# A change to a kernel

A Trainium2 kernel in Tile. Each change is traced through the code before it is run; then its result is given, and at the end why.

## The inputs

From the reference program:

~~~python
D_MODEL = 1024
BATCH = 1
SEQ = 1024
DEPTH = 1
CHUNK = 64
Q_BLOCK = 128
MIX = D_MODEL
W_LRU = MIX // 2
LRU_BLOCKS = 8
LRU_BW = W_LRU // LRU_BLOCKS
LRU_C = 8.0
CONV_A = 4
SB_HEADS = 4
SB_DH = MIX // 4 // SB_HEADS
SB_W = SB_HEADS * SB_DH
DF_HEADS = 4
DF_DV = MIX // 4 // DF_HEADS
DF_DQK = DF_DV // 2
DF_W = DF_HEADS * DF_DV
D_FF = ((8 * D_MODEL // 3 + 255) // 256) * 256
CONV_FF = 3
EPS = 1e-6
IN_SIZES = [W_LRU, W_LRU, SB_W, SB_W, SB_W, DF_W, DF_W, DF_W]
P_IN = sum(IN_SIZES)
kernel_name = 'hybrid_rglru_stickbreak_diffattn_convffn'
_drawn_inputs = setup_inputs
def setup_inputs(seed: int = 0) -> dict:
    key = jax.random.key(seed)
    ks = jax.random.split(key, 24)
    f32 = jnp.float32
    def nrm(k, shape, fan_in):
        return jax.random.normal(k, shape, f32) * (fan_in ** -0.5)
    def gain(k, shape):
        return 1.0 + 0.02 * jax.random.normal(k, shape, f32)
    def small(k, shape):
        return 0.01 * jax.random.normal(k, shape, f32)
    a_c = jax.random.uniform(ks[8], (DEPTH, W_LRU), f32, minval=0.9, maxval=0.999)
    a_base = a_c ** (1.0 / LRU_C)
    return {
        'x': jax.random.normal(ks[0], (BATCH, SEQ, D_MODEL), f32),
        'norm1_g': gain(ks[1], (DEPTH, D_MODEL)),
        'w_in': nrm(ks[2], (DEPTH, D_MODEL, P_IN), D_MODEL),
        'conv_a_w': nrm(ks[3], (DEPTH, CONV_A, W_LRU), CONV_A),
        'conv_a_b': small(ks[4], (DEPTH, W_LRU)),
        'w_rgate': nrm(ks[5], (DEPTH, LRU_BLOCKS, LRU_BW, LRU_BW), LRU_BW),
        'b_rgate': small(ks[6], (DEPTH, W_LRU)),
        'w_igate': nrm(ks[7], (DEPTH, LRU_BLOCKS, LRU_BW, LRU_BW), LRU_BW),
        'b_igate': small(ks[9], (DEPTH, W_LRU)),
        'lru_lambda': jnp.log(a_base) - jnp.log1p(-a_base),
        'lam_q1': 0.1 * jax.random.normal(ks[10], (DEPTH, DF_DQK), f32),
        'lam_k1': 0.1 * jax.random.normal(ks[11], (DEPTH, DF_DQK), f32),
        'lam_q2': 0.1 * jax.random.normal(ks[12], (DEPTH, DF_DQK), f32),
        'lam_k2': 0.1 * jax.random.normal(ks[13], (DEPTH, DF_DQK), f32),
        'subln_g': gain(ks[14], (DEPTH, DF_DV)),
        'w_out': nrm(ks[15], (DEPTH, MIX, D_MODEL), MIX),
        'norm2_g': gain(ks[16], (DEPTH, D_MODEL)),
        'w_ff_up': nrm(ks[17], (DEPTH, D_MODEL, 2 * D_FF), D_MODEL),
        'conv_ff_w': nrm(ks[18], (DEPTH, CONV_FF, 2 * D_FF), CONV_FF),
        'conv_ff_b': small(ks[19], (DEPTH, 2 * D_FF)),
        'w_ff_down': nrm(ks[20], (DEPTH, D_FF, D_MODEL), D_FF),
        'final_g': gain(ks[21], (D_MODEL,)),
    }
def setup_inputs(seed=0):
    import zlib
    import numpy as np
    out = dict(_drawn_inputs(seed))
    spreads = {}
    factors = {'norm1_g': 2.986,
     'b_rgate': 31.432,
     'b_igate': 30.299,
     'lam_q2': 200.0,
     'subln_g': 26.122,
     'norm2_g': 4.36,
     'conv_ff_b': 23.028,
     'final_g': 20.753,
     'conv_a_b': 3.01}
    for name, (base, spread) in spreads.items():
        noise = np.random.default_rng([zlib.crc32(name.encode()), seed]).standard_normal(out[name].shape)
        drawn = base * np.exp(spread * noise) if base else spread * noise
        out[name] = __import__('jax').numpy.asarray(drawn.astype(out[name].dtype))
    for name, factor in factors.items():
        out[name] = (out[name] * factor).astype(out[name].dtype)
    return out
~~~

## The kernel

This version passes the check below.

~~~python
from contextlib import ExitStack, contextmanager
import concourse.bass as bass
import concourse.tile as tile
from concourse import bass_utils, mybir
from concourse.masks import make_identity
from concourse._compat import with_exitstack
F32 = mybir.dt.float32
F32R = mybir.dt.float32r
I32 = mybir.dt.int32
AF = mybir.ActivationFunctionType
ALU = mybir.AluOpType
PSUM = bass.MemoryType.PSUM
DRAM = bass.MemoryType.DRAM
P = 128
S = 1024
D = 1024
KT = D // P
HALF = 512
EPS = 1e-6
D_FF = 2816
NF = D_FF // P
LRU_C = 8.0
DF_SCALE = 32.0 ** -0.5
SB_SCALE = 64.0 ** -0.5
SLOPES = [2.0 ** (-2.0 * (h + 1)) for h in range(4)]
NEG = -1.0e30
LAM_INIT = 0.8 - 0.6 * 1.0
RSQRT_SEED = 0x5F3759DF
LATE = 0
CHORE = 0
FILL_0 = 8.0
FILL_D = 2.6
FILL_S = 2.6
@with_exitstack
def hybrid_trunk(ctx: ExitStack, tc: tile.TileContext, x, norm1_g, w_in, conv_a_w, conv_a_b,
                 w_rgate, b_rgate, w_igate, b_igate, lru_lambda, lam_q1, lam_k1, lam_q2, lam_k2,
                 subln_g, w_out, norm2_g, w_ff_up, conv_ff_w, conv_ff_b, w_ff_down, final_g, out):
    nc = tc.nc
    V, A, G, T = nc.vector, nc.scalar, nc.gpsimd, nc.tensor
    const = ctx.enter_context(tc.tile_pool(name="const", bufs=1))
    small = ctx.enter_context(tc.tile_pool(name="small", bufs=4))
    big = ctx.enter_context(tc.tile_pool(name="big", bufs=6))
    wst = ctx.enter_context(tc.tile_pool(name="wst", bufs=2))
    dram = ctx.enter_context(tc.tile_pool(name="dram", bufs=1, space=DRAM))
    ps2 = ctx.enter_context(tc.tile_pool(name="ps2", bufs=2, space=PSUM))
    bc = ExitStack()
    ps1 = bc.enter_context(tc.tile_pool(name="ps1", bufs=1, space=PSUM))
    def b16(name, shape=(P, 8, HALF)):
        return big.tile(list(shape), F32R, tag="b16", name=name)
    def two_banks(name):
        return ps2.tile([P, S], F32, tag="two", name=name)
    def bank_t(name):
        return ps1.tile([P, HALF], F32, tag="tp", name=name, bufs=2)
    jobs = []
    job_no = {}
    dma_done = [0]
    split_done = [0]
    parts = {}
    raws = {}
    def add_cols(name, w2d, c0):
        job_no[name] = len(jobs)
        jobs.append((name, w2d[:, c0:c0 + P].rearrange("(k p) c -> p k c", p=P), True, None))
    def add_row(name, w2d, k, dst=None):
        job_no[name] = len(jobs)
        jobs.append((name, w2d[k * P:(k + 1) * P, :], False, dst))
    def load_to(n):
        while dma_done[0] < min(n, len(jobs)):
            name, src, cols, _ = jobs[dma_done[0]]
            shape = [P, 8, P] if cols else [P, D]
            raw = wst.tile(shape, F32, tag="wraw", name=f"raw_{name}")
            nc.sync.dma_start(raw, src)
            raws[dma_done[0]] = raw
            dma_done[0] += 1
    def split_to(n):
        load_to(n)
        while split_done[0] < min(n, len(jobs)):
            i = split_done[0]
            name, src, cols, dst = jobs[i]
            shape = [P, 8, P] if cols else [P, D]
            if dst is None:
                hi = wst.tile(shape, F32R, tag="whi", name=f"hi_{name}")
                lo = wst.tile(shape, F32R, tag="wlo", name=f"lo_{name}")
            else:
                hi, lo = dst()
            raw = raws.pop(i)
            A.copy(hi, raw)
            V.tensor_tensor(lo, raw, hi, ALU.subtract)
            parts[name] = (hi, lo)
            split_done[0] += 1
    def weights(name):
        n = job_no[name]
        split_to(n + 1)
        load_to(n + 2)
        return parts.pop(name)
    def ahead(name, more=1):
        n = job_no[name]
        split_to(n + 1 + more)
        load_to(n + 3)
    FT = {}
    for p in range(2):
        FT[f"dk{p}"], FT[f"dq{p}"], FT[f"dv{p}"] = 2048 + P * p, 1792 + P * p, 2304 + P * p
        FT[f"sk{p}"], FT[f"sq{p}"], FT[f"sv{p}"] = 1280 + P * p, 1024 + P * p, 1536 + P * p
    for c in range(4):
        FT[f"xa{c}"], FT[f"ya{c}"] = P * c, 512 + P * c
    first = ["xa0", "ya0", "dk0", "dq0", "dv0"]
    later = ["dk1", "dq1", "dv1", "sk0", "sq0", "sv0", "xa1", "ya1", "sk1", "sq1", "sv1", "xa2",
             "ya2", "xa3", "ya3"]
    for nm in first + later:
        add_cols(nm, w_in[0], FT[nm])
    STREAM = [6, 0, 1, 7]
    KEEP = [4, 2, 3, 5]
    kept = {}
    keep_dst = {}
    for grp in range(4):
        for kt in STREAM:
            add_row(f"wo{grp}_{kt}", w_out[0], kt)
        if grp == 0:
            for kt in KEEP:
                add_row(f"wo{grp}_{kt}", w_out[0], kt, lambda kt=kt: keep_dst["f"](kt))
    NG = NF // 2
    dws = {}
    def down_dst(f):
        g, q = f // 2, f % 2
        if q == 0:
            dws[g] = b16(f"dw_{g}", (P, 2, 2, D))
        return dws[g][:, q, 0, :], dws[g][:, q, 1, :]
    for g in range(NG + 1):
        if g < NG:
            for f in (2 * g, 2 * g + 1):
                add_cols(f"u{f}", w_ff_up[0], f * P)
                add_cols(f"u{NF + f}", w_ff_up[0], (NF + f) * P)
        if g > 0:
            for f in (2 * g - 2, 2 * g - 1):
                add_row(f"wd{f}", w_ff_down[0], f, lambda f=f: down_dst(f))
    ident = const.tile([P, P], F32, name="ident")
    make_identity(nc, ident)
    zero = const.tile([P, P], F32, name="zero")
    bones = const.tile([P, P], F32, name="bones")
    pcol = const.tile([P, 32], F32, name="pcol")
    fcol = const.tile([P, 4 * 44], F32, name="fcol")
    gsub = const.tile([P, 1], F32, name="gsub")
    nlam = const.tile([P, 1], F32, name="nlam")
    spc = const.tile([P, 8], F32, name="spc")
    dfs = const.tile([P, 2], F32, name="dfs")
    caw = lambda k, c: pcol[:, 4 * k + c:4 * k + c + 1]
    cab = lambda c: pcol[:, 16 + c:17 + c]
    brg = lambda c: pcol[:, 20 + c:21 + c]
    big_b = lambda c: pcol[:, 24 + c:25 + c]
    ffw = lambda k, f: fcol[:, 44 * k + f:44 * k + f + 1]
    ffb = lambda f: fcol[:, 132 + f:133 + f]
    def rsqrt_col(ss, scale):
        v = small.tile([P, 1], F32, tag="rv", name="rv")
        y = small.tile([P, 1], F32, tag="ry", name="ry")
        q = small.tile([P, 1], F32, tag="rq", name="rq")
        V.tensor_scalar(v, ss, scale, EPS, ALU.mult, ALU.add)
        A.activation(y, v, AF.Sqrt)
        V.reciprocal(y, y)
        V.scalar_tensor_tensor(q, y, y, v, ALU.mult, ALU.mult)
        V.tensor_scalar(q, q, -0.5, 1.5, ALU.mult, ALU.add)
        V.tensor_tensor(y, y, q, ALU.mult)
        return y
    def rsqrt_bits(ss, n, scale):
        v = small.tile([P, n], F32, tag="bv", name="bv", bufs=2)
        y = small.tile([P, n], F32, tag="by", name="by", bufs=2)
        q = small.tile([P, n], F32, tag="bq", name="bq", bufs=2)
        V.tensor_scalar(v, ss, scale, EPS, ALU.mult, ALU.add)
        V.tensor_scalar(q.bitcast(I32), v.bitcast(I32), 1, None, ALU.logical_shift_right)
        V.tensor_scalar(y.bitcast(I32), q.bitcast(I32), -1, RSQRT_SEED, ALU.mult, ALU.add)
        for _ in range(3):
            V.tensor_tensor(q, y, y, ALU.mult)
            V.tensor_tensor(q, q, v, ALU.mult)
            V.tensor_scalar(q, q, -0.5, 1.5, ALU.mult, ALU.add)
            V.tensor_tensor(y, y, q, ALU.mult)
        return y
    def transpose_split(hn, hh, hl, t):
        q = (t % 4) * P
        for j in range(2):
            ps = bank_t(f"tp_{t}_{j}").rearrange("p (a b) -> p a b", a=4)
            for k in range(4):
                T.transpose(out=ps[:, k, :], in_=hn[:, (4 * j + k) * P:(4 * j + k + 1) * P], identity=ident)
            h = hh[:, 4 * j:4 * j + 4, q:q + P]
            A.copy(h, ps)
            V.tensor_tensor(hl[:, 4 * j:4 * j + 4, q:q + P], ps, h, ALU.subtract)
    def normed(xt, gb, hn, t):
        ss = small.tile([P, 1], F32, tag="ss", name="ss")
        A.activation(hn, xt, AF.Square, accum_out=ss)
        r = rsqrt_col(ss, 1.0 / D)
        V.scalar_tensor_tensor(hn, xt, r, gb, ALU.mult, ALU.mult)
    @contextmanager
    def later_by(n):
        tc.cur_priority += n
        yield
        tc.cur_priority -= n
    qk_dram = {}
    mix_dram = {}
    att_stack = ExitStack()
    att = att_stack.enter_context(tc.tile_pool(name="att", bufs=1))
    def at4(name):
        return att.tile([P, S + 8], F32, tag="at", name=name, bufs=5)
    def lr(name):
        return att.tile([P, S + 8], F32, tag="lr", name=name, bufs=5)
    def c2(name, dt=F32R):
        return att.tile([P, HALF], dt, tag="c2", name=name, bufs=8)
    gb1 = att.tile([P, S], F32, tag="o", name="gb1")
    xts = []
    for t in range(8):
        xt = (lr if t < 5 else at4)(f"x1_{t}")[:, 0:D]
        nc.sync.dma_start(xt, x[0, t * P:(t + 1) * P, :])
        if t == 0:
            nc.sync.dma_start(gb1, norm1_g.broadcast_to([P, D]))
        if t == 3:
            load_to(1)
        if t == 5:
            load_to(2)
        xts.append(xt)
    hTh = [b16("hTh0"), b16("hTh1")]
    hTl = [b16("hTl0"), b16("hTl1")]
    def mm3(ps, hi, lo, k, h, cs):
        T.matmul(ps, lhsT=hi[:, k, :], rhs=hTh[h][:, k, cs], start=(k == 0), stop=False)
        T.matmul(ps, lhsT=hi[:, k, :], rhs=hTl[h][:, k, cs], start=False, stop=False)
        T.matmul(ps, lhsT=lo[:, k, :], rhs=hTh[h][:, k, cs], start=False, stop=(k == KT - 1))
    def setup():
        G.memset(zero, 0.0)
        G.memset(bones, 0.0)
        G.memset(bones[0:64, 0:64], 1.0)
        G.memset(bones[64:128, 64:128], 1.0)
        for h in range(4):
            G.memset(dfs[64 * (h % 2):64 * (h % 2) + 64, h // 2:h // 2 + 1], DF_SCALE / SLOPES[h])
        prow = c2("prow", F32)[0:32, 0:P]
        r0 = 0
        for t, n in ((conv_a_w, 16), (conv_a_b, 4), (b_rgate, 4), (b_igate, 4), (lru_lambda, 4)):
            flat = t.rearrange("a b c -> (a b c)") if len(t.shape) == 3 else t.rearrange("a b -> (a b)")
            nc.sync.dma_start(prow[r0:r0 + n, :], flat.rearrange("(r p) -> r p", p=P))
            r0 += n
        pt = bank_t("pt")
        T.transpose(out=pt[:, 0:32], in_=prow, identity=ident[0:32, 0:32])
        V.tensor_copy(pcol, pt[:, 0:32])
        for hh in range(2):
            nc.sync.dma_start(gsub[64 * hh:64 * hh + 64, :], subln_g.rearrange("a d -> d a"))
        V.tensor_scalar(gsub, gsub, 1.0 - LAM_INIT, None, ALU.mult)
        wk = c2("wk", F32)
        lq = wk[:, 0:128].rearrange("p (a b) -> p a b", a=4)
        for j, t in enumerate((lam_q1, lam_k1, lam_q2, lam_k2)):
            nc.sync.dma_start(lq[:, j, :], t.broadcast_to([P, 32]))
        lprod = wk[:, 128:192].rearrange("p (a b) -> p a b", a=2)
        ls = wk[:, 192:194]
        V.tensor_tensor(lprod, lq[:, 0::2, :], lq[:, 1::2, :], ALU.mult)
        V.tensor_reduce(ls, lprod, mybir.AxisListType.X, ALU.add)
        A.activation(ls, ls, AF.Exp)
        V.tensor_tensor(nlam, ls[:, 1:2], ls[:, 0:1], ALU.subtract)
        V.tensor_scalar(nlam, nlam, -LAM_INIT, None, ALU.add)
        lam = pcol[:, 28:32]
        nl, ab, z, z2, po = (wk[:, 200 + 8 * j:204 + 8 * j] for j in range(5))
        V.tensor_scalar(nl, lam, -1.0, None, ALU.mult)
        V.tensor_tensor(ab, lam, nl, ALU.min)
        A.activation(ab, ab, AF.Exp)
        V.tensor_scalar(z, ab, 2.0, None, ALU.add)
        V.reciprocal(z, z)
        V.tensor_tensor(z, z, ab, ALU.mult)
        V.tensor_tensor(z2, z, z, ALU.mult)
        V.memset(po, 1.0 / 15.0)
        for n in (13, 11, 9, 7, 5, 3, 1):
            V.tensor_tensor(po, po, z2, ALU.mult)
            V.tensor_scalar(po, po, 1.0 / n, None, ALU.add)
        V.tensor_tensor(po, po, z, ALU.mult)
        V.tensor_scalar(po, po, 2.0, None, ALU.mult)
        V.tensor_scalar(nl, nl, 0.0, None, ALU.max)
        V.tensor_tensor(po, po, nl, ALU.add)
        V.tensor_scalar(spc[:, 0:4], po, -LRU_C, None, ALU.mult)
        V.tensor_scalar(spc[:, 4:8], po, LRU_C, None, ALU.mult)
    def setup_ff():
        cfw = conv_ff_w.rearrange("a b (r p) -> (a b r) p", p=P)
        cfb = conv_ff_b.rearrange("a (r p) -> (a r) p", p=P)
        for j in range(2):
            frow = c2(f"frow{j}", F32)[0:88, 0:P]
            if j == 0:
                nc.sync.dma_start(frow, cfw[0:88])
            else:
                nc.sync.dma_start(frow[0:44], cfw[88:132])
                nc.sync.dma_start(frow[44:88], cfb)
            pf = bank_t(f"pf{j}")
            T.transpose(out=pf[:, 0:88], in_=frow, identity=ident[0:88, 0:88])
            V.tensor_copy(fcol[:, 88 * j:88 * j + 88], pf[:, 0:88])
    tab = att.tile([P, S], F32, name="tab")
    def setup_tab():
        tabi = at4("tabi")[:, 0:S].bitcast(I32)
        G.iota(tabi, pattern=[[-1, S]], base=896, channel_multiplier=1)
        V.tensor_copy(tab, tabi)
        V.scalar_tensor_tensor(tab, tab, -1.0, tab, ALU.mult, ALU.min)
        G.memset(tab[0:64, S - 64:S], NEG)
    def spill(key, n, scale):
        feats = P // n
        dt = dram.tile([n, 2, feats, S], F32, name=f"d_{key}")
        qk_dram[key] = dt
        def consume(h, ps):
            cs = slice(h * HALF, (h + 1) * HALF)
            hi = c2(f"sh_{key}_{h}")
            lo = c2(f"sl_{key}_{h}")
            src = ps
            if scale is not None:
                src = c2(f"sf_{key}_{h}", F32)
                A.activation(src, ps, AF.Identity, scale=scale)
            A.copy(hi, src)
            V.tensor_tensor(lo, src, hi, ALU.subtract)
            nc.sync.dma_start(dt[:, 0, :, cs], hi.bitcast(F32))
            nc.sync.dma_start(dt[:, 1, :, cs], lo.bitcast(F32))
        return consume
    vts = {}
    def values(key):
        def consume(h, ps):
            if h == 0:
                vts[key] = att.tile([P, 8, 2, 2, 64], F32R, tag="vt", name=f"v_{key}", bufs=2)
            vt = vts[key]
            sf = c2(f"vf_{key}_{h}", F32)
            A.copy(sf, ps)
            tp = bank_t(f"vp_{key}_{h}")
            tpv = tp.rearrange("p (a b c) -> p a b c", a=4, b=2)
            for tb in range(4):
                T.transpose(out=tp[:, tb * P:(tb + 1) * P], in_=sf[:, tb * P:(tb + 1) * P], identity=ident)
            hi = vt[:, 4 * h:4 * h + 4, :, 0, :]
            A.copy(hi, tpv)
            V.tensor_tensor(vt[:, 4 * h:4 * h + 4, :, 1, :], tpv, hi, ALU.subtract)
        return consume
    lru = {}
    chores = []
    def chore(n=1):
        for _ in range(n):
            if not chores:
                return
            with later_by(CHORE):
                if next(chores[0], "end") == "end":
                    chores.pop(0)
    def branch_x(c):
        def consume(h, ps):
            if h == 0:
                chore(1000)
                lru[c] = {"xa": lr(f"xa_{c}")}
                G.memset(lru[c]["xa"][:, 0:3], 0.0)
            A.copy(lru[c]["xa"][:, 3 + h * HALF:3 + (h + 1) * HALF], ps)
            if h == 1:
                chores.append(recur_gates(c))
        return consume
    def branch_y(c):
        def consume(h, ps):
            if h == 0:
                lru[c]["ya"] = lr(f"ya_{c}")
            A.copy(lru[c]["ya"][:, h * HALF:(h + 1) * HALF], ps)
            if h == 1:
                chores.append(recur_scan(c))
        return consume
    def recur_gates(c):
        st = lru[c]
        xa = st["xa"]
        xc = lr(f"xc_{c}")[:, 0:S]
        A.activation(xc, xa[:, 3:3 + S], AF.Identity, bias=cab(c), scale=caw(3, c))
        yield
        for k in (2, 1, 0):
            V.scalar_tensor_tensor(xc, xa[:, k:k + S], caw(k, c), xc, ALU.mult, ALU.add)
            yield
        wg = []
        for nm, w in (("r", w_rgate), ("i", w_igate)):
            raw = c2(f"g{nm}_{c}", F32)
            G.memset(raw[:, 0:P], 0.0)
            for b in range(2):
                nc.sync.dma_start(raw[64 * b:64 * b + 64, 64 * b:64 * b + 64], w[0, 2 * c + b])
            gh = att.tile([P, P], F32R, tag="gw", name=f"gh{nm}_{c}", bufs=4)
            gl = att.tile([P, P], F32R, tag="gw", name=f"gl{nm}_{c}", bufs=4)
            V.tensor_copy(gh, raw[:, 0:P])
            V.tensor_tensor(gl, raw[:, 0:P], gh, ALU.subtract)
            wg.append((gh, gl))
        st["r"] = lr(f"r_{c}")[:, 0:S]
        st["i"] = lr(f"i_{c}")[:, 0:S]
        for h in range(2):
            cs = slice(h * HALF, (h + 1) * HALF)
            xh = c2(f"xh_{c}_{h}")
            xl = c2(f"xl_{c}_{h}")
            A.copy(xh, xc[:, cs])
            V.tensor_tensor(xl, xc[:, cs], xh, ALU.subtract)
            for nm, (gh, gl), b in (("r", wg[0], brg(c)), ("i", wg[1], big_b(c))):
                gp = bank_t(f"gp{nm}_{c}_{h}")
                T.matmul(gp, lhsT=gh, rhs=xh, start=True, stop=False)
                T.matmul(gp, lhsT=gh, rhs=xl, start=False, stop=False)
                T.matmul(gp, lhsT=gl, rhs=xh, start=False, stop=True)
                A.activation(st[nm][:, cs], gp, AF.Sigmoid, bias=b)
            yield
        V.tensor_tensor(st["i"], st["i"], xc, ALU.mult)
        yield
    def recur_scan(c):
        st = lru[c]
        r, i, ya = st["r"], st["i"], st["ya"][:, 0:S]
        a = lr(f"a_{c}")[:, 0:S]
        th = lr(f"th_{c}")[:, 0:S]
        A.activation(a, r, AF.Exp, scale=spc[:, c:c + 1])
        A.activation(th, r, AF.Tanh, scale=spc[:, 4 + c:5 + c])
        yield
        V.tensor_tensor(r, a, a, ALU.mult)
        V.scalar_tensor_tensor(th, r, 1.0, th, ALU.add, ALU.mult)
        yield
        A.activation(th, th, AF.Sqrt)
        A.activation(ya, ya, AF.Gelu_apprx_tanh)
        yield
        V.tensor_tensor(i, i, th, ALU.mult)
        yield
        V.tensor_tensor_scan(th, a, i, 0.0, ALU.mult, ALU.add)
        yield
        V.tensor_tensor(th, th, ya, ALU.mult)
        yield
        store_mixed(c, th, f"a{c}")
        lru.pop(c)
    def store_mixed(kt, o, name):
        md = dram.tile([2, P, S], F32, name=f"m_{kt}")
        mix_dram[kt] = md
        for h in range(2):
            cs = slice(h * HALF, (h + 1) * HALF)
            hi = c2(f"mh_{name}_{h}")
            lo = c2(f"ml_{name}_{h}")
            A.copy(hi, o[:, cs])
            V.tensor_tensor(lo, o[:, cs], hi, ALU.subtract)
            nc.gpsimd.dma_start(md[0, :, cs], hi.bitcast(F32))
            nc.gpsimd.dma_start(md[1, :, cs], lo.bitcast(F32))
    consumers = {}
    for p in range(2):
        consumers[f"dk{p}"] = spill(f"dk{p}", 4, None)
        consumers[f"dq{p}"] = spill(f"dq{p}", 4, dfs[:, p:p + 1])
        consumers[f"dv{p}"] = values(f"dv{p}")
        consumers[f"sk{p}"] = spill(f"sk{p}", 2, None)
        consumers[f"sq{p}"] = spill(f"sq{p}", 2, None)
        consumers[f"sv{p}"] = values(f"sv{p}")
    for c in range(4):
        consumers[f"xa{c}"] = branch_x(c)
        consumers[f"ya{c}"] = branch_y(c)
    def project(name, early=False):
        hi, lo = weights(name)
        for h in range(2):
            if early:
                ps = two_banks(f"pj_{name}_{h}")[:, 0:HALF]
            else:
                ps = ps1.tile([P, HALF], F32, tag="pj", name=f"pj_{name}_{h}")
            for k in range(KT):
                mm3(ps, hi, lo, k, h, slice(0, HALF))
                if h == 0 and k == 5:
                    ahead(name)
                if k == KT - 1:
                    consumers[name](h, ps)
                yield
    done = set(first)
    def all_projections():
        for nm in later:
            yield from project(nm)
            done.add(nm)
    filler = all_projections()
    debt = [0.0]
    PIECE = 0.65
    def fill(us):
        debt[0] += us
        while debt[0] > 0:
            debt[0] -= PIECE
            with later_by(LATE):
                if next(filler, "end") == "end":
                    debt[0] = 0.0
                    return
    def need(*names):
        while not all(n in done for n in names):
            if next(filler, "end") == "end":
                return
    hn1 = {}
    def norm1(t):
        hn1[t] = at4(f"hn1_{t}")[:, 0:D]
        normed(xts[t], gb1, hn1[t], t)
    norm1(0)
    for t in range(8):
        if t < 7:
            norm1(t + 1)
        transpose_split(hn1[t], hTh[t // 4], hTl[t // 4], t)
    for n, nm in enumerate(first):
        for _ in project(nm, early=True):
            pass
        if n == 0:
            setup()
        if n == 1:
            setup_tab()
    with later_by(LATE):
        setup_ff()
    def scores(ps, W, mms):
        Wr = (W + 255) // 256 * 256
        for c0 in range(0, Wr, 512):
            n = min(512, Wr - c0)
            for m, (l, r) in enumerate(mms):
                T.matmul(ps[:, c0:c0 + n], lhsT=l, rhs=r[:, c0:c0 + n], start=(m == 0), stop=(m == len(mms) - 1))
    stacks = {}
    def load_stack(kind, h):
        p, hh = h // 2, h % 2
        st = b16(f"st_{kind}{h}", (P, 4, S))
        stacks[kind, h] = st
        dqt, dkt = qk_dram[f"{kind}q{p}"], qk_dram[f"{kind}k{p}"]
        if kind == "d":
            for sub in range(2):
                e = 2 * hh + sub
                nc.sync.dma_start(st[:, 2 * sub, :].bitcast(F32),
                                  dqt[e:e + 1].rearrange("a h p t -> a (h p) t").broadcast_to([2, 64, S]))
                for hl in range(2):
                    nc.sync.dma_start(st[64 * hl:64 * hl + 64, 2 * sub + 1, :].bitcast(F32),
                                      dkt[e:e + 1, hl].broadcast_to([2, 32, S]))
        else:
            nc.sync.dma_start(st[:, 0, :].bitcast(F32), dqt[hh:hh + 1].rearrange("a h p t -> (a h p) t"))
            for hl in range(2):
                nc.sync.dma_start(st[:, 1 + hl, :].bitcast(F32), dkt[hh:hh + 1, hl].broadcast_to([2, 64, S]))
    def part_a(kind, h, i, n):
        W = P * (i + 1)
        st = stacks[kind, h]
        if kind == "d":
            mx = small.tile([P, 2], F32, tag="mx", name=f"mx_{h}_{i}")
            sm = small.tile([P, 2], F32, tag="sm", name=f"sm_{h}_{i}")
            es = []
            for sub in range(2):
                ps = two_banks(f"sd_{h}_{i}_{sub}")
                scores(ps, W, [(st[:, 2 * sub, i * P:(i + 1) * P], st[:, 2 * sub + 1, :])])
                e = at4(f"e_{h}_{i}_{sub}")
                V.tensor_tensor_reduce(e[:, 0:W], ps[:, 0:W], tab[:, S - W:S], SLOPES[h], 3.0 * NEG,
                                       ALU.add, ALU.max, mx[:, sub:sub + 1])
                V.tensor_scalar(mx[:, sub:sub + 1], mx[:, sub:sub + 1], -1.0, None, ALU.mult)
                A.activation(e[:, 0:W], e[:, 0:W], AF.Exp, bias=mx[:, sub:sub + 1], accum_out=sm[:, sub:sub + 1])
                es.append(e)
                if sub == 0:
                    yield
            held[n] = (es, sm)
            return
        ps = two_banks(f"ss_{h}_{i}")
        q = st[:, 0, i * P:(i + 1) * P]
        scores(ps, W, [(q, st[:, 1, :]), (q, st[:, 2, :])])
        gam = at4(f"gam_{h}_{i}")
        bet = at4(f"bet_{h}_{i}")
        A.activation(gam[:, 0:W], ps[:, 0:W], AF.Sigmoid, scale=-SB_SCALE)
        A.activation(bet[:, 0:W], ps[:, 0:W], AF.Sigmoid, scale=SB_SCALE)
        for t, fv in ((gam, 1.0), (bet, 0.0)):
            G.affine_select(out=t[:, W - P:W], in_=t[:, W - P:W], pattern=[[-1, P]],
                            compare_op=ALU.is_ge, fill=fv, base=-1, channel_multiplier=1)
        G.memset(gam[:, W:W + 1], 1.0)
        held[n] = (gam, bet)
        yield
    def part_b(kind, h, i, held):
        W = P * (i + 1)
        if kind == "d":
            es, sm = held
            V.reciprocal(sm, sm)
            V.tensor_tensor(sm[:, 1:2], sm[:, 1:2], nlam, ALU.mult)
            V.tensor_scalar(es[1][:, 0:W], es[1][:, 0:W], sm[:, 1:2], None, ALU.mult)
            V.scalar_tensor_tensor(es[0][:, 0:W], es[0][:, 0:W], sm[:, 0:1], es[1][:, 0:W], ALU.mult, ALU.add)
            return es[0]
        gam, bet = held
        V.tensor_tensor_scan(gam[:, 0:W][:, ::-1], gam[:, 0:W][:, ::-1], gam[:, 0:W][:, ::-1],
                             1.0, ALU.mult, ALU.bypass)
        V.tensor_tensor(bet[:, 0:W], bet[:, 0:W], gam[:, 1:W + 1], ALU.mult)
        return bet
    def weighted(ptiles, vt, hh, j, o, name):
        av = ps1.tile([P, 256], F32, tag="av", name=f"av_{name}")
        held = None
        def gather(c, hi, lo):
            for kb in range(2):
                vv = vt[:, 2 * c + kb, hh, :, :].rearrange("p a b -> p (a b)")
                T.matmul(av, lhsT=vv, rhs=hi[:, kb, :], start=(c == 0 and kb == 0), stop=False)
                T.matmul(av, lhsT=vv, rhs=lo[:, kb, :], start=False, stop=(c == j and kb == 1))
        for c in range(j + 1):
            tp = bank_t(f"pt_{name}_{c}").rearrange("p (a b c) -> p a b c", a=2, b=2)
            for kb in range(2):
                for qi in range(2):
                    src = zero if (c == j and kb == 1 and qi == 0) else \
                        ptiles[qi][:, (2 * c + kb) * P:(2 * c + kb + 1) * P]
                    T.transpose(out=tp[:, kb, qi, :], in_=src, identity=ident)
            hi = c2(f"ph_{name}_{c}").rearrange("p (a b) -> p a b", a=2)
            lo = c2(f"pl_{name}_{c}").rearrange("p (a b) -> p a b", a=2)
            tpv = tp.rearrange("p a b c -> p a (b c)")
            A.copy(hi, tpv)
            V.tensor_tensor(lo, tpv, hi, ALU.subtract)
            if held is not None:
                gather(*held)
            held = (c, hi, lo)
            yield
        yield
        gather(*held)
        mine = slice(64 * hh, 64 * hh + 64)
        other = slice(64 - 64 * hh, 128 - 64 * hh)
        sh = c2(f"sh_{name}", F32)
        A.copy(sh[mine, 0:256], av[other])
        V.tensor_tensor(o[mine, 256 * j:256 * j + 256], av[mine], sh[mine, 0:256], ALU.add)
    def sub_norm(p, o):
        ss = bank_t(f"ssq_{p}")
        for c in range(2):
            cs = slice(c * HALF, (c + 1) * HALF)
            sq = c2(f"sq_{p}_{c}", F32)
            A.activation(sq, o[:, cs], AF.Square)
            for b in range(4):
                q = 4 * c + b
                T.matmul(ss[:, 2 * q:2 * q + 2], lhsT=sq[:, b * P:(b + 1) * P], rhs=bones[:, 0:65:64],
                         start=True, stop=True)
        y = rsqrt_bits(ss[:, 0:16], 16, 1.0 / 64)
        yield
        for c in range(2):
            cs = slice(c * HALF, (c + 1) * HALF)
            bc_ = c2(f"bc_{p}_{c}", F32)
            V.tensor_copy(bc_.rearrange("p (q h d) -> p q h d", q=4, h=2),
                          y[:, 8 * c:8 * c + 8].rearrange("p (q h) -> p q h", h=2).unsqueeze(3)
                          .broadcast_to([P, 4, 2, 64]))
            ps = bank_t(f"rb_{p}_{c}")
            for b in range(4):
                T.transpose(out=ps[:, b * P:(b + 1) * P], in_=bc_[:, b * P:(b + 1) * P], identity=ident)
            V.scalar_tensor_tensor(o[:, cs], o[:, cs], gsub, ps, ALU.mult, ALU.mult)
            yield
        store_mixed(6 + p, o, f"d{p}")
    heads = [("d", h) for h in range(4)] + [("s", h) for h in range(4)]
    tiles = [(kind, h, i) for kind, h in heads for i in range(8)]
    outs = {}
    mixed = {}
    late = []
    def load_mixed():
        for g in range(2):
            mixed[g] = (b16(f"mh{g}"), b16(f"ml{g}"))
        for g in range(2):
            for kt in STREAM + KEEP[:-1]:
                if kt in mix_dram:
                    load_mixed_tile(g, kt)
                else:
                    late.append(kt)
    def load_mixed_tile(g, kt):
        mh, ml = mixed[g]
        cs = slice(g * HALF, (g + 1) * HALF)
        nc.sync.dma_start(mh[:, kt, :].bitcast(F32), mix_dram[kt][0, :, cs])
        nc.sync.dma_start(ml[:, kt, :].bitcast(F32), mix_dram[kt][1, :, cs])
    def finish(kind, h, j):
        p = h // 2
        if (kind, h) == ("s", 3):
            cs = slice(256 * j, 256 * j + 256)
            mh, ml = mixed[j // 2]
            ms = slice((j % 2) * 256, (j % 2) * 256 + 256)
            A.copy(mh[:, 5, ms], outs[kind, p][:, cs])
            V.tensor_tensor(ml[:, 5, ms], outs[kind, p][:, cs], mh[:, 5, ms], ALU.subtract)
        elif j == 3 and h % 2 == 1:
            if kind == "d":
                extra.append(sub_norm(p, outs[kind, p]))
            else:
                store_mixed(4 + p, outs[kind, p], f"s{p}")
    load_stack("d", 0)
    load_stack("d", 1)
    held = {}
    probs = {}
    pending = None
    extra = []
    def drain(gen):
        for _ in gen:
            pass
    def tile_a(n):
        if n >= len(tiles):
            return
        kind, h, i = tiles[n]
        yield from part_a(kind, h, i, n)
    fill(FILL_0)
    drain(tile_a(0))
    for n, (kind, h, i) in enumerate(tiles):
        p, hh, j = h // 2, h % 2, i // 2
        if n + 1 < len(tiles):
            k2, h2, i2 = tiles[n + 1]
            if i2 == 0:
                need(f"{k2}k{h2 // 2}", f"{k2}q{h2 // 2}", f"{k2}v{h2 // 2}")
                if (k2, h2) not in stacks:
                    load_stack(k2, h2)
            if i2 == 4:
                hn_ = heads.index((k2, h2)) + 1
                if hn_ < 8 and heads[hn_] not in stacks:
                    k3, h3 = heads[hn_]
                    need(f"{k3}k{h3 // 2}", f"{k3}q{h3 // 2}")
                    load_stack(k3, h3)
        if (kind, h, i) == ("s", 3, 2):
            need(*later)
            chore(1000)
            load_mixed()
        if i == 0 and hh == 0:
            outs[kind, p] = None
        pieces = []
        if pending is not None:
            gen, fin_args, nst = pending
            if i % 2 == 0:
                pieces += [gen] * ((nst + 1) // 2)
            else:
                pieces += [gen] * (nst // 2 + 1)
        if extra:
            pieces = [extra[0]] * 4 + pieces
        nxt = tile_a(n + 1)
        sched = []
        k = len(pieces)
        sched += pieces[:k // 2] + ["b"] + [nxt] + pieces[k // 2:] + [nxt, nxt]
        r = (FILL_D if kind == "d" else FILL_S) * (0.5 + 0.5 * (i + 1) / 4.5) / len(sched)
        chore(2)
        for pc_ in sched:
            if pc_ == "b":
                probs[i % 2] = part_b(kind, h, i, held.pop(n))
            elif next(pc_, "end") == "end":
                if extra and pc_ is extra[0]:
                    extra.pop(0)
                continue
            fill(r)
        if i % 2 == 1:
            if pending is not None:
                gen, fin_args, _ = pending
                drain(gen)
                finish(*fin_args)
            if outs[kind, p] is None:
                outs[kind, p] = att.tile([P, S], F32, tag="o", name=f"o_{kind}{p}")
            pending = (weighted([probs[0], probs[1]], vts[f"{kind}v{p}"], hh, j, outs[kind, p], f"{kind}{h}_{j}"),
                       (kind, h, j), j + 2)
    while next(filler, "end") != "end":
        pass
    gen, fin_args, _ = pending
    drain(gen)
    finish(*fin_args)
    for g in range(2):
        for kt in STREAM + KEEP[:-1]:
            if kt in late:
                load_mixed_tile(g, kt)
    att_stack.close()
    fin = ctx.enter_context(tc.tile_pool(name="fin", bufs=1))
    acc = [fin.tile([P, D], F32, name=f"acc_{t}") for t in range(8)]
    tmp_stack = ExitStack()
    tmp = tmp_stack.enter_context(tc.tile_pool(name="tmpc", bufs=1))
    keep_dst["f"] = lambda kt: (tmp.tile([P, D], F32R, name=f"kh_{kt}"), tmp.tile([P, D], F32R, name=f"kl_{kt}"))
    gb2 = tmp.tile([P, D], F32, name="gb2")
    nc.sync.dma_start(gb2, norm2_g.broadcast_to([P, D]))
    h2h, h2l = [None, None], [None, None]
    hns = {}
    def norm2(t):
        hn = tmp.tile([P, D], F32, tag="hn", name=f"hn2_{t}", bufs=2)
        normed(acc[t], gb2, hn, t)
        hns[t] = hn
    def norm2_t(t):
        if t % 4 == 0:
            h2h[t // 4], h2l[t // 4] = b16(f"h2h{t // 4}"), b16(f"h2l{t // 4}")
        transpose_split(hns.pop(t), h2h[t // 4], h2l[t // 4], t)
    for grp in range(4):
        toks = (2 * grp, 2 * grp + 1)
        pss = {t: two_banks(f"oc_{t}") for t in toks}
        for ki, kt in enumerate(STREAM + KEEP):
            if kt in kept:
                hi, lo = kept[kt]
            else:
                nm = f"wo{grp}_{kt}"
                hi, lo = weights(nm)
                ahead(nm)
                if kt in KEEP:
                    kept[kt] = (hi, lo)
            for t in toks:
                mh, ml = mixed[t // 4]
                tsl = slice((t % 4) * P, (t % 4 + 1) * P)
                for n in range(2):
                    ns = slice(n * HALF, (n + 1) * HALF)
                    T.matmul(pss[t][:, ns], lhsT=mh[:, kt, tsl], rhs=hi[:, ns], start=(ki == 0), stop=False)
                    T.matmul(pss[t][:, ns], lhsT=mh[:, kt, tsl], rhs=lo[:, ns], start=False, stop=False)
                    T.matmul(pss[t][:, ns], lhsT=ml[:, kt, tsl], rhs=hi[:, ns], start=False, stop=(ki == 7))
            if ki == 1:
                for t in toks:
                    nc.sync.dma_start(acc[t], x[0, t * P:(t + 1) * P, :])
            if ki == 3 and grp > 0:
                for t in (2 * grp - 2, 2 * grp - 1):
                    norm2_t(t)
        for t in toks:
            V.tensor_tensor(acc[t], acc[t], pss[t], ALU.add)
            norm2(t)
    def up_half(ps, hi, lo, h):
        for k in range(KT):
            hs = slice(h * HALF, (h + 1) * HALF)
            T.matmul(ps[:, hs], lhsT=hi[:, k, :], rhs=h2h[h][:, k, :], start=(k == 0), stop=False)
            T.matmul(ps[:, hs], lhsT=hi[:, k, :], rhs=h2l[h][:, k, :], start=False, stop=False)
            T.matmul(ps[:, hs], lhsT=lo[:, k, :], rhs=h2h[h][:, k, :], start=False, stop=(k == KT - 1))
    wa = weights("u0")
    pa = two_banks("up_0")
    up_half(pa, *wa, 0)
    ahead("u0")
    wb = weights(f"u{NF}")
    pb_ = two_banks(f"up_{NF}")
    up_half(pb_, *wb, 0)
    for t in (6, 7):
        norm2_t(t)
    up_half(pa, *wa, 1)
    up_half(pb_, *wb, 1)
    ahead(f"u{NF}")
    tmp_stack.close()
    bc.close()
    ff = ctx.enter_context(tc.tile_pool(name="ff", bufs=1))
    psd = ctx.enter_context(tc.tile_pool(name="psd", bufs=2, space=PSUM))
    early = {0: pa, NF: pb_}
    def up(f):
        if f in early:
            ps = early.pop(f)
        else:
            hi, lo = weights(f"u{f}")
            ps = two_banks(f"up_{f}")
            up_half(ps, hi, lo, 0)
            ahead(f"u{f}", 2 if (f >= NF and f % 2 == 1 and f > NF + 1) else 1)
            up_half(ps, hi, lo, 1)
        cv = ff.tile([P, S], F32, tag="cv", name=f"cv_{f}", bufs=4)
        A.activation(cv, ps, AF.Identity, bias=ffb(f), scale=ffw(2, f))
        for k in (1, 0):
            d = 2 - k
            V.scalar_tensor_tensor(cv[:, d:], ps[:, 0:S - d], ffw(k, f), cv[:, d:], ALU.mult, ALU.add)
        return cv
    def gated(f):
        ga = up(f)
        A.activation(ga, ga, AF.Silu)
        va = up(NF + f)
        V.tensor_tensor(va, va, ga, ALU.mult)
        gh = ff.tile([P, S], F32R, tag="g", name=f"gh_{f}", bufs=6)
        gl = ff.tile([P, S], F32R, tag="g", name=f"gl_{f}", bufs=6)
        A.copy(gh, va)
        V.tensor_tensor(gl, va, gh, ALU.subtract)
        return gh, gl
    gfin = ff.tile([P, D], F32, name="gfin")
    nc.sync.dma_start(gfin, final_g.rearrange("(a d) -> a d", a=1).broadcast_to([P, D]))
    def down(g, gs, last):
        for q in range(2):
            weights(f"wd{2 * g + q}")
        dw = dws.pop(g)
        for t in range(8):
            ts_ = slice(t * P, (t + 1) * P)
            ps = psd.tile([P, D], F32, tag="dn", name=f"dn_{g}_{t}")
            for n in range(2):
                ns = slice(n * HALF, (n + 1) * HALF)
                for q in range(2):
                    gh, gl = gs[q]
                    T.matmul(ps[:, ns], lhsT=gh[:, ts_], rhs=dw[:, q, 0, ns], start=(q == 0), stop=False)
                    T.matmul(ps[:, ns], lhsT=gh[:, ts_], rhs=dw[:, q, 1, ns], start=False, stop=False)
                    T.matmul(ps[:, ns], lhsT=gl[:, ts_], rhs=dw[:, q, 0, ns], start=False, stop=(q == 1))
            V.tensor_tensor(acc[t], acc[t], ps, ALU.add)
            if t == 4 and not last:
                ahead(f"wd{2 * g + 1}")
            if last:
                ss = small.tile([P, 1], F32, tag="ss", name="ss")
                o = ff.tile([P, D], F32, tag="cv", name=f"o_{t}", bufs=4)
                A.activation(o, acc[t], AF.Square, accum_out=ss)
                r = rsqrt_col(ss, 1.0 / D)
                V.scalar_tensor_tensor(o, acc[t], r, gfin, ALU.mult, ALU.mult)
                nc.sync.dma_start(out[0, t * P:(t + 1) * P, :], o)
    prev = None
    for g in range(NG):
        gs = [gated(f) for f in (2 * g, 2 * g + 1)]
        if prev is not None:
            down(*prev, False)
        prev = (g, gs)
    down(*prev, True)
_INS = ['x', 'norm1_g', 'w_in', 'conv_a_w', 'conv_a_b', 'w_rgate', 'b_rgate', 'w_igate', 'b_igate',
        'lru_lambda', 'lam_q1', 'lam_k1', 'lam_q2', 'lam_k2', 'subln_g', 'w_out', 'norm2_g',
        'w_ff_up', 'conv_ff_w', 'conv_ff_b', 'w_ff_down', 'final_g']
_OUTS = [((1, 1024, 1024), 'float32')]
def kernel(**inputs):
    import numpy as _np
    import concourse.bacc as _bacc
    import concourse.tile as _tile
    from concourse import mybir as _mybir
    from concourse.bass_utils import run_bass_kernel_spmd as _run
    nc = _bacc.Bacc("TRN2", target_bir_lowering=False, num_devices=1)
    arrays, args = {}, []
    for name in _INS:
        a = _np.ascontiguousarray(inputs[name])
        arrays[f"in_{name}_dram"] = a
        args.append(nc.dram_tensor(f"in_{name}_dram", a.shape, _mybir.dt.from_np(a.dtype), kind="ExternalInput").ap())
    for i, (shape, dtype) in enumerate(_OUTS):
        dt = _mybir.dt.from_np(_np.dtype(dtype))
        args.append(nc.dram_tensor(f"out_{i}_dram", shape, dt, kind="ExternalOutput").ap())
    with _tile.TileContext(nc) as tc:
        hybrid_trunk(tc, *args)
    r = _run(nc, [arrays], core_ids=[0])
    return r.results[0]["out_0_dram"]
~~~

## The check

Each version is built for the chip and then run in the instruction-level simulator with its race detector on. The run must end, and the outputs must be finite and agree with the reference within bounds. A version can fail by a data race, a semaphore race, a deadlock, NaN or inf, wrong values, a read of memory that it has not written, or a refusal by the build. The simulator fills memory that was never written with NaN and refuses most reads of bytes that still belong to an earlier tile. Tile gives a tile its slot at its first write; tiles of one tag take their slots in the order in which the code first writes them, while other ready work may be reordered; a deadlock over slots is found when the kernel is built. The race detector takes semaphore waits and drains, with what follows from them, as order. Queue order serves between TensorE's matmuls and transposes, except in the row-tile case below; on another engine it does not order a compute instruction's write after an earlier compute instruction's read, whatever the distance. It also counts as data races, when nothing orders them, two engines on one PSUM bank and 32-partition quadrant, reads included; two matmuls from different row tiles of one tiling mode into one bank and quadrant; and two Pool instructions in which different Q7 cores both read or both write the same 16 partitions, the cores being counted from each operand's start partition. A wait on an engine's compute instruction covers its earlier compute instructions. Most reads of SBUF or PSUM bytes last written under another tensor's name are refused, padding included.

## Change 1, to the kernel above

~~~diff
--- before.py
+++ after.py
@@ -29,8 +29,7 @@
 LATE = 0
 CHORE = 0
 FILL_0 = 8.0
-FILL_D = 2.6
-FILL_S = 2.6
+FILL = (3.6, 3.6, 3.6, 3.6, 3.5, 3.5, 2.6, 1.0)
 @with_exitstack
 def hybrid_trunk(ctx: ExitStack, tc: tile.TileContext, x, norm1_g, w_in, conv_a_w, conv_a_b,
                  w_rgate, b_rgate, w_igate, b_igate, lru_lambda, lam_q1, lam_k1, lam_q2, lam_k2,
@@ -102,9 +101,9 @@
         FT[f"sk{p}"], FT[f"sq{p}"], FT[f"sv{p}"] = 1280 + P * p, 1024 + P * p, 1536 + P * p
     for c in range(4):
         FT[f"xa{c}"], FT[f"ya{c}"] = P * c, 512 + P * c
-    first = ["xa0", "ya0", "dk0", "dq0", "dv0"]
-    later = ["dk1", "dq1", "dv1", "sk0", "sq0", "sv0", "xa1", "ya1", "sk1", "sq1", "sv1", "xa2",
-             "ya2", "xa3", "ya3"]
+    first = ["dk0", "dq0", "dv0"]
+    later = ["xa0", "ya0", "dk1", "dq1", "dv1", "xa1", "ya1", "sk0", "sq0", "sv0", "xa2", "ya2",
+             "sk1", "sq1", "sv1", "xa3", "ya3"]
     for nm in first + later:
         add_cols(nm, w_in[0], FT[nm])
     STREAM = [6, 0, 1, 7]
@@ -142,18 +141,28 @@
     nlam = const.tile([P, 1], F32, name="nlam")
     spc = const.tile([P, 8], F32, name="spc")
     dfs = const.tile([P, 2], F32, name="dfs")
+    G.memset(zero, 0.0)
+    G.memset(bones, 0.0)
+    G.memset(bones[0:64, 0:64], 1.0)
+    G.memset(bones[64:128, 64:128], 1.0)
+    for h in range(4):
+        G.memset(dfs[64 * (h % 2):64 * (h % 2) + 64, h // 2:h // 2 + 1], DF_SCALE / SLOPES[h])
     caw = lambda k, c: pcol[:, 4 * k + c:4 * k + c + 1]
     cab = lambda c: pcol[:, 16 + c:17 + c]
     brg = lambda c: pcol[:, 20 + c:21 + c]
     big_b = lambda c: pcol[:, 24 + c:25 + c]
     ffw = lambda k, f: fcol[:, 44 * k + f:44 * k + f + 1]
     ffb = lambda f: fcol[:, 132 + f:133 + f]
-    def rsqrt_col(ss, scale):
+    def rsqrt_start(xt, sq, scale):
+        ss = small.tile([P, 1], F32, tag="ss", name="ss")
+        A.activation(sq, xt, AF.Square, accum_out=ss)
         v = small.tile([P, 1], F32, tag="rv", name="rv")
         y = small.tile([P, 1], F32, tag="ry", name="ry")
-        q = small.tile([P, 1], F32, tag="rq", name="rq")
         V.tensor_scalar(v, ss, scale, EPS, ALU.mult, ALU.add)
         A.activation(y, v, AF.Sqrt)
+        return v, y
+    def rsqrt_end(v, y):
+        q = small.tile([P, 1], F32, tag="rq", name="rq")
         V.reciprocal(y, y)
         V.scalar_tensor_tensor(q, y, y, v, ALU.mult, ALU.mult)
         V.tensor_scalar(q, q, -0.5, 1.5, ALU.mult, ALU.add)
@@ -182,9 +191,7 @@
             A.copy(h, ps)
             V.tensor_tensor(hl[:, 4 * j:4 * j + 4, q:q + P], ps, h, ALU.subtract)
     def normed(xt, gb, hn, t):
-        ss = small.tile([P, 1], F32, tag="ss", name="ss")
-        A.activation(hn, xt, AF.Square, accum_out=ss)
-        r = rsqrt_col(ss, 1.0 / D)
+        r = rsqrt_end(*rsqrt_start(xt, hn, 1.0 / D))
         V.scalar_tensor_tensor(hn, xt, r, gb, ALU.mult, ALU.mult)
     @contextmanager
     def later_by(n):
@@ -220,12 +227,6 @@
         T.matmul(ps, lhsT=hi[:, k, :], rhs=hTl[h][:, k, cs], start=False, stop=False)
         T.matmul(ps, lhsT=lo[:, k, :], rhs=hTh[h][:, k, cs], start=False, stop=(k == KT - 1))
     def setup():
-        G.memset(zero, 0.0)
-        G.memset(bones, 0.0)
-        G.memset(bones[0:64, 0:64], 1.0)
-        G.memset(bones[64:128, 64:128], 1.0)
-        for h in range(4):
-            G.memset(dfs[64 * (h % 2):64 * (h % 2) + 64, h // 2:h // 2 + 1], DF_SCALE / SLOPES[h])
         prow = c2("prow", F32)[0:32, 0:P]
         r0 = 0
         for t, n in ((conv_a_w, 16), (conv_a_b, 4), (b_rgate, 4), (b_igate, 4), (lru_lambda, 4)):
@@ -431,9 +432,11 @@
         consumers[f"ya{c}"] = branch_y(c)
     def project(name, early=False):
         hi, lo = weights(name)
+        if early:
+            both = two_banks(f"pj_{name}")
         for h in range(2):
             if early:
-                ps = two_banks(f"pj_{name}_{h}")[:, 0:HALF]
+                ps = both[:, h * HALF:(h + 1) * HALF]
             else:
                 ps = ps1.tile([P, HALF], F32, tag="pj", name=f"pj_{name}_{h}")
             for k in range(KT):
@@ -443,6 +446,16 @@
                 if k == KT - 1:
                     consumers[name](h, ps)
                 yield
+    def start_pair(n0, n1):
+        w = [weights(n0), weights(n1)]
+        ps = [two_banks(f"pj_{n0}"), two_banks(f"pj_{n1}")]
+        for h in range(2):
+            for i, nm in enumerate((n0, n1)):
+                for k in range(KT):
+                    mm3(ps[i][:, h * HALF:(h + 1) * HALF], *w[i], k, h, slice(0, HALF))
+                consumers[nm](h, ps[i][:, h * HALF:(h + 1) * HALF])
+            if h == 0:
+                ahead(n1)
     done = set(first)
     def all_projections():
         for nm in later:
@@ -464,21 +477,26 @@
             if next(filler, "end") == "end":
                 return
     hn1 = {}
-    def norm1(t):
-        hn1[t] = at4(f"hn1_{t}")[:, 0:D]
-        normed(xts[t], gb1, hn1[t], t)
-    norm1(0)
-    for t in range(8):
-        if t < 7:
-            norm1(t + 1)
-        transpose_split(hn1[t], hTh[t // 4], hTl[t // 4], t)
-    for n, nm in enumerate(first):
-        for _ in project(nm, early=True):
-            pass
-        if n == 0:
-            setup()
-        if n == 1:
-            setup_tab()
+    with tc.manual_schedule(engines={nc.scalar.engine, nc.vector.engine}):
+        s1 = {}
+        for t in range(10):
+            if t < 8:
+                hn1[t] = at4(f"hn1_{t}")[:, 0:D]
+                s1[t] = rsqrt_start(xts[t], hn1[t], 1.0 / D)
+            if 1 <= t < 9:
+                r = rsqrt_end(*s1.pop(t - 1))
+                V.scalar_tensor_tensor(hn1[t - 1], xts[t - 1], r, gb1, ALU.mult, ALU.mult)
+            if t >= 2:
+                transpose_split(hn1[t - 2], hTh[(t - 2) // 4], hTl[(t - 2) // 4], t - 2)
+            if t == 4:
+                split_to(1)
+            if t == 5:
+                split_to(2)
+    start_pair(first[0], first[1])
+    for _ in project(first[2], early=True):
+        pass
+    setup()
+    setup_tab()
     with later_by(LATE):
         setup_ff()
     def scores(ps, W, mms):
@@ -688,7 +706,7 @@
         sched = []
         k = len(pieces)
         sched += pieces[:k // 2] + ["b"] + [nxt] + pieces[k // 2:] + [nxt, nxt]
-        r = (FILL_D if kind == "d" else FILL_S) * (0.5 + 0.5 * (i + 1) / 4.5) / len(sched)
+        r = FILL[min(n // 8, 7)] * (0.5 + 0.5 * (i + 1) / 4.5) / len(sched)
         chore(2)
         for pc_ in sched:
             if pc_ == "b":
@@ -831,10 +849,8 @@
             if t == 4 and not last:
                 ahead(f"wd{2 * g + 1}")
             if last:
-                ss = small.tile([P, 1], F32, tag="ss", name="ss")
                 o = ff.tile([P, D], F32, tag="cv", name=f"o_{t}", bufs=4)
-                A.activation(o, acc[t], AF.Square, accum_out=ss)
-                r = rsqrt_col(ss, 1.0 / D)
+                r = rsqrt_end(*rsqrt_start(acc[t], o, 1.0 / D))
                 V.scalar_tensor_tensor(o, acc[t], r, gfin, ALU.mult, ALU.mult)
                 nc.sync.dma_start(out[0, t * P:(t + 1) * P, :], o)
     prev = None
~~~

### Trace

1. Hunks in order.
- `FILL_D`, `FILL_S` become the 8-entry tuple `FILL`.
- `first` shrinks to dk0, dq0, dv0. `later` becomes 17 names starting xa0, ya0. Job order in `jobs` changes with it.
- Pool memsets of `zero`, `bones`, `dfs` move from `setup` to the const section.
- `rsqrt_col` splits into `rsqrt_start` (tags ss, rv, ry) and `rsqrt_end` (tag rq). `normed` uses both.
- `project(early=True)` takes one two-bank tile and uses its halves.
- New `start_pair` uses two "two" tiles and the whi/wlo/wraw tags.
- The norm1 loop becomes a three-stage pipeline in `tc.manual_schedule` (tags at, tp, small, whi, wlo). `setup` and `setup_tab` move after dv0.
- `r` uses `FILL[min(n // 8, 7)]`.
- The last `down` uses the split rsqrt.

2. Names. `FILL_D` and `FILL_S` were read only in the `r` line, which is replaced. The 64 tiles give n // 8 in 0..7, in range. `both` is bound only when early and read only when early. `rsqrt_col` has no remaining caller. `tc.manual_schedule` and `nc.scalar.engine` are defined outside the printed lines, so their behaviour beyond the stated engine set cannot be checked here.

3. Moved memsets. Who writes `dfs` before dq0 reads it? `spill("dq0", 4, dfs[:, 0:1])` runs in `start_pair`, before `setup`; the memsets now stand before that. `zero` and `bones` are read much later. The Pool sequence is unchanged internally: `bones` 0:128, then 0:64, then 64:128, then `dfs` in pieces of 64 partitions. The `bones` overwrites are same-tile WAW dependencies that Tile tracks, and the `dfs` pieces are disjoint bytes. The neighbour before is `make_identity`, the one after is the iota into `tabi`; both touch other bytes. Closed.

4. Does hn1 fit the "at" tag? It has 5 slots; x1_5, x1_6, x1_7 hold three, leaving two. At t=0 hn1_0 takes one, at t=1 hn1_1 the other. At t=2 `A.activation(sq, xt, AF.Square...)` on hn1_2 needs a third while `transpose_split(hn1[0])` stands later in the code. Can that lock?
- hn1_0 is normalised by Vector at t=1, already earlier in the forced order.
- Its transposes are on TensorE, which is not in the engine set, and need tp_0_0 and tp_0_1: two tp slots, both free.
- So all eight transposes run with no Scalar evacuation, hn1_0 is released, and Square(2) proceeds.

5. Middle trip, t=4. Square(4) needs hn1_2 released. Its transposes need tp_2_0 and tp_2_1, freed by the copies and subtracts of tp_1_0 and tp_1_1. Those are issued at t=3, before Square(4) on Scalar, and their Vector halves come after STT(2) at t=3 and depend on nothing at t=4. No cycle. Trips 6 and 7 also gain x1_5's slot, after STT(5) at t=6. Trips 8 and 9 only drain. Slots come from a free pool rather than a ring, so x1_5 living long does not block hn1_2.

6. Cross-engine order in the block. Scalar at t: Square_t, Sqrt_t, two copies for t-2. Vector at t: v_t, four ops for t-1, STT(t-1), two subtracts for t-2. Sqrt_t waits v_t, which waits Square_t; `reciprocal` for t-1 needs Sqrt of the previous trip. Everything points backward. Small tags have 4 buffers; at most two (v, y) pairs live. The split at t=4 and t=5 copies raw_dk0 and raw_dq0, whose loads were issued by `load_to(1)` and `load_to(2)` in the x loop; whi and wlo have 2 slots each. Closed.

7. `start_pair` and whi. Is a third hi asked for while two are live? `ahead(n1)` after h=0 calls `split_to(3)`: hi_dv0 needs hi_dk0's slot, whose last readers, the dk0 h=1 matmuls, come later in the code. Those matmuls need hTh1 and hTl1 (written in the block), hi/lo_dk0, and the second half of `ps[0]`, already slotted. They do not need Scalar's hi_dv0 copy, and PE holds nothing ahead of them that does. PE finishes dk0, the slot frees, the copy goes. wlo is the same. `load_to(4)` puts raw_xa0 into raw_dq0's slot, free after the split. No cycle.

8. PSUM. The tag "two" has two tiles of two banks (4 banks), tp 2, pj 1, av 1: 8 in all, as before. Each half is 512 fp32, 2 KiB, one bank. While a consumer reads half 0, matmuls write half 1, another bank. Start=True at k=0 clears the whole bank on its quadrants, as the Trainium skill's PSUM page states; each half is its own bank, so neither group clears the other. dv0's `both` takes a freed "two" slot after dk0's consumers. Closed.

9. Does the faster fill break the "vt" tag (2 slots, order dv0, dv1, sv0, sv1)? sv0 needs dv0 released; dv0 is last read by head d1's j=3 `weighted`, drained at n=17. One projection is 16 pieces of 0.65. sv0 is index 9, so its first consume is piece 152. Upper bound by n=17: `fill(8.0)` gives 13; two heads give at most 2 × 8 × 3.6 / 0.65 ≈ 89; tiles 16 and 17 about 7. That is about 109, below 152, and the forced `need` at n=15 asks only to 80. sv1 (index 14) first consumes at piece 232; dv1 is drained at n=33. By then at most about 13 + 176 + 7 = 196, with 160 forced at n=31. Safe. The new order puts sv0 later than before, which pays for the faster rate.

10. "lr" with xa0 and ya0 in the filler. Per channel: xa, ya, xc, r, i, then a and th. xa ends with the taps and xc ends with `st["i"] * xc`, both before a and th. Five at most live. `chore(1000)` at the next xa flushes the previous channel, whose ya precedes it in `later`. `pcol` and `spc` are written by `setup`, before the first `fill`. x1_0..4 are released after STT. Closed.

11. Stacks and b16: hT holds 4 of 6, d0 and d1 take two, and st_d2 at n+1=12 follows d0's last scores. `load_mixed` stands after `need(*later)` and `chore(1000)`, so hT is free and a3 is in `mix_dram`. Closed.

12. c2 (8 slots): only `weighted`'s held pair crosses yields; spills take three, gates at most two raws and a pair, each consumed before the next yield. The final `down` writes `o` by Square, then STT, with the same order and values as before. No arithmetic changed anywhere.

13. Weighing. The riskiest new accesses are Square(2) on hn1_2 and hi_dv0, each asking for a slot whose release stands later in the code. Both releases rest on TensorE work independent of the blocked Scalar instruction: the transposes into two free tp slots, and the dk0 h=1 matmuls into an already slotted `ps[0]`. No failure follows from any step; what remains open is the unseen handling of `manual_schedule`. The forecast is a pass, with a slot deadlock as the next likeliest outcome.

Verdict before the run: it passes the check (chance of passing: 80 in 100).

### Result

The version passed the check.

## Why change 1 passed

A near version read memory that it had not written, or went out of bounds:

~~~text
RuntimeError: Attempt to read data for sbuf tensor dfs_87 (id: 14) accessed memory that's uninitialized
~~~

From that version to this one:

~~~diff
--- before.py
+++ after.py
@@ -142,4 +142,10 @@
     spc = const.tile([P, 8], F32, name="spc")
     dfs = const.tile([P, 2], F32, name="dfs")
+    G.memset(zero, 0.0)
+    G.memset(bones, 0.0)
+    G.memset(bones[0:64, 0:64], 1.0)
+    G.memset(bones[64:128, 64:128], 1.0)
+    for h in range(4):
+        G.memset(dfs[64 * (h % 2):64 * (h % 2) + 64, h // 2:h // 2 + 1], DF_SCALE / SLOPES[h])
     caw = lambda k, c: pcol[:, 4 * k + c:4 * k + c + 1]
     cab = lambda c: pcol[:, 16 + c:17 + c]
@@ -222,10 +228,4 @@
         T.matmul(ps, lhsT=lo[:, k, :], rhs=hTh[h][:, k, cs], start=False, stop=(k == KT - 1))
     def setup():
-        G.memset(zero, 0.0)
-        G.memset(bones, 0.0)
-        G.memset(bones[0:64, 0:64], 1.0)
-        G.memset(bones[64:128, 64:128], 1.0)
-        for h in range(4):
-            G.memset(dfs[64 * (h % 2):64 * (h % 2) + 64, h // 2:h // 2 + 1], DF_SCALE / SLOPES[h])
         prow = c2("prow", F32)[0:32, 0:P]
         r0 = 0
~~~

The easiest break is the read of `dfs` in `consumers[f"dq{p}"] = spill(f"dq{p}", 4, dfs[:, p:p + 1])`. Its consumer runs `A.activation(src, ps, AF.Identity, scale=scale)` during dq0, which `start_pair(first[0], first[1])` now issues. In the kernel before the change, `first` began with xa0 and `setup()` ran after it, ahead of dq0, so the `dfs` memsets inside `setup` came in time. The change drops xa0 and ya0 from `first` and calls `setup()` only after dv0.

The near version kept those memsets in `setup`, so the dq0 activation came before any write of its scale operand; the message names `dfs_87` as uninitialized. The lines that differ only move the memsets. With `G.memset(dfs[64 * (h % 2):64 * (h % 2) + 64, h // 2:h // 2 + 1], DF_SCALE / SLOPES[h])` straight after the tile is made, all four 64-partition pieces are written earlier in the code, and Tile orders the read after them.

The deciding rule, from the check and the message, is that bytes must be written before they are read. Tile derives dependencies from accesses traced so far, so a later write cannot supply an earlier read. `zero` and `bones` moved too, but are read only in attention, after `setup()`.

On a chip. No chip run of this version is shown, and a pass in the simulator leaves that open.

The trace in hindsight. The forecast was right. Step 3 decided it: it asked who writes `dfs` before dq0 and found the moved memsets. Step 5 is false in "Trips 6 and 7 also gain x1_5's slot": Square(6) precedes STT(5), and v_6, ahead of STT(5) in forced Vector order, waits for Square(6), so only trip 7 can gain it; trip 6 takes hn1_4's slot. Step 9's "176" is 177 by its own formula, making about 197, still below 232. The build settles the doubt about slot cycles. Steps 4 to 6 leaned on `manual_schedule`, whose body is left out, as step 2 said.

To carry over. When projections are reordered and a setup call is moved behind them, list every constant the setup writes and find its first reader in the new code order, including scale operands captured in closures such as the one `spill` returns.
